# Paired up-projections in the feed-forward tail, with a matching weight-stream order, a new product order in the down-projection, and a wider epsilon tile

A Trainium2 kernel in Tile, reviewed for correctness before it was run.

## The reference

~~~python
import math
import jax, jax.numpy as jnp
from jax import lax
import numpy as np
D_MODEL = 2048
BATCH = 1
SEQ = 256
DEPTH = 1
DEC_BATCH = 8
DEC_SEQ = 4
PAST_LEN = 2048
PAGE_SIZE = 128
A_WIDTH = D_MODEL // 2
N_HEADS_A = 4
DV_A = A_WIDTH // N_HEADS_A
DK_A = DV_A // 2
B_WIDTH = D_MODEL - A_WIDTH
DK_B = 128
N_HEADS_B = B_WIDTH // DK_B
DV_B = B_WIDTH // N_HEADS_B
D_FF = 5504
CONV_W = 3
CHUNK = 64
EPS = 1e-5
ALPHA = (2 * DEPTH) ** 0.25
BETA = (8 * DEPTH) ** -0.25
PROJ_SIZES = (N_HEADS_A * DK_A, N_HEADS_A * DK_A, A_WIDTH, N_HEADS_A, N_HEADS_A, A_WIDTH,
              N_HEADS_B * DK_B, N_HEADS_B * DK_B, B_WIDTH, B_WIDTH)
D_IN = sum(PROJ_SIZES)
kernel_name = 'hymba_mlstm_hgrn2_convffn_deepnorm_adaln_step'
def _split(z, sizes):
    out = []
    start = 0
    for s in sizes:
        out.append(z[..., start:start + s])
        start += s
    return out
def layer_norm(x, g=None, b=None):
    xf = x.astype(jnp.float32)
    mu = jnp.mean(xf, axis=-1, keepdims=True)
    var = jnp.mean(jnp.square(xf - mu), axis=-1, keepdims=True)
    y = (xf - mu) * lax.rsqrt(var + EPS)
    if g is not None:
        y = y * g.astype(jnp.float32) + b.astype(jnp.float32)
    return y.astype(x.dtype)
def _head_rms(h, g):
    hn = h * lax.rsqrt(jnp.mean(jnp.square(h), axis=-1, keepdims=True) + EPS)
    return hn.reshape(h.shape[0], h.shape[1], -1) * g.astype(jnp.float32)
def _to_chunks(t, L):
    B, T, H, d = t.shape
    return t.reshape(B, T // L, L, H, d).transpose(1, 0, 3, 2, 4)
def _from_chunks(t):
    NC, B, H, L, d = t.shape
    return t.transpose(1, 0, 3, 2, 4).reshape(B, NC * L, H, d)
def _mlstm_chunk(carry, xs):
    C, n, m = carry
    q, k, v, logi, logf = xs
    L = q.shape[2]
    b = jnp.cumsum(logf, axis=-1)
    causal = jnp.tril(jnp.ones((L, L), dtype=bool))
    D = jnp.where(causal, b[..., :, None] - b[..., None, :] + logi[..., None, :], -jnp.inf)
    inter = b + m[..., None]
    m_t = jnp.maximum(inter, jnp.max(D, axis=-1))
    w_inter = jnp.exp(inter - m_t)
    S = jnp.einsum('bhtd,bhsd->bhts', q, k) * jnp.exp(D - m_t[..., None])
    num = w_inter[..., None] * jnp.einsum('bhtd,bhde->bhte', q, C) + jnp.einsum('bhts,bhse->bhte', S, v)
    den = w_inter * jnp.einsum('bhtd,bhd->bht', q, n) + jnp.sum(S, axis=-1)
    h = num / jnp.maximum(jnp.abs(den), jnp.exp(-m_t))[..., None]
    dec_end = b[..., -1:] - b + logi
    inter_end = b[..., -1] + m
    m_new = jnp.maximum(inter_end, jnp.max(dec_end, axis=-1))
    wk = jnp.exp(dec_end - m_new[..., None])
    sc = jnp.exp(inter_end - m_new)
    C_new = sc[..., None, None] * C + jnp.einsum('bhs,bhsd,bhse->bhde', wk, k, v)
    n_new = sc[..., None] * n + jnp.einsum('bhs,bhsd->bhd', wk, k)
    return (C_new, n_new, m_new), h
def _hgrn2_chunk(S, xs):
    q, k, logf, v = xs
    L = q.shape[2]
    b = jnp.cumsum(logf, axis=2)
    causal = jnp.tril(jnp.ones((L, L), dtype=bool))
    dec = jnp.where(causal[:, :, None], b[:, :, :, None, :] - b[:, :, None, :, :], -jnp.inf)
    A = jnp.einsum('bhtd,bhtsd,bhsd->bhts', q, jnp.exp(dec), k)
    o = jnp.einsum('bhtd,bhde->bhte', q * jnp.exp(b), S) + jnp.einsum('bhts,bhse->bhte', A, v)
    wk = k * jnp.exp(b[:, :, -1:] - b)
    S_new = jnp.exp(b[:, :, -1])[..., None] * S + jnp.einsum('bhsd,bhse->bhde', wk, v)
    return S_new, o
def _layer(x, c, C0, n0, m0, S0, buf0, lb, w_ada, b_ada, w_in, b_gate_a, norm_a, norm_b,
           w_out, ln1_g, ln1_b, w_up, conv_w, conv_b, w_down, ln2_g, ln2_b):
    B, T, _ = x.shape
    L = math.gcd(T, CHUNK)
    f32 = jnp.float32
    mod = jax.nn.silu(c) @ w_ada + b_ada
    sh1, sc1, g1, sh2, sc2, g2 = jnp.split(mod[:, None, :], 6, axis=-1)
    h = layer_norm(x) * (1 + sc1) + sh1
    z = (h @ w_in).astype(f32)
    qa, ka, va, ia, fa, oa, fb, qb, vb, gb = _split(z, PROJ_SIZES)
    qa = qa.reshape(B, T, N_HEADS_A, DK_A) * DK_A ** -0.5
    ka = ka.reshape(B, T, N_HEADS_A, DK_A)
    va = va.reshape(B, T, N_HEADS_A, DV_A)
    logi = ia + b_gate_a[0].astype(f32)
    logf = jax.nn.log_sigmoid(fa + b_gate_a[1].astype(f32))
    xs_a = (_to_chunks(qa, L), _to_chunks(ka, L), _to_chunks(va, L),
            _to_chunks(logi[..., None], L)[..., 0], _to_chunks(logf[..., None], L)[..., 0])
    (C1, n1, m1), ha = lax.scan(_mlstm_chunk, (C0.astype(f32), n0.astype(f32), m0.astype(f32)), xs_a)
    ya = _head_rms(_from_chunks(ha), norm_a) * jax.nn.sigmoid(oa)
    lbh = lb.astype(f32).reshape(N_HEADS_B, DK_B)
    fb = fb.reshape(B, T, N_HEADS_B, DK_B)
    logfb = jnp.log(lbh + (1 - lbh) * jax.nn.sigmoid(fb))
    kb = (1 - lbh) * jax.nn.sigmoid(-fb)
    qb = qb.reshape(B, T, N_HEADS_B, DK_B)
    vb = vb.reshape(B, T, N_HEADS_B, DV_B)
    xs_b = (_to_chunks(qb, L), _to_chunks(kb, L), _to_chunks(logfb, L), _to_chunks(vb, L))
    S1, hb = lax.scan(_hgrn2_chunk, S0.astype(f32), xs_b)
    yb = _head_rms(_from_chunks(hb), norm_b) * jax.nn.silu(gb)
    mix = jnp.concatenate([ya, yb], axis=-1).astype(x.dtype) @ w_out
    x1 = layer_norm(ALPHA * x + g1 * mix, ln1_g, ln1_b)
    h2 = layer_norm(x1) * (1 + sc2) + sh2
    a, u = jnp.split(h2 @ w_up, 2, axis=-1)
    ext = jnp.concatenate([buf0.astype(a.dtype), a], axis=1)
    conv = conv_b
    for j in range(CONV_W):
        conv = conv + conv_w[j] * ext[:, j:j + T]
    ff = (jax.nn.gelu(conv, approximate=False) * u) @ w_down
    x2 = layer_norm(ALPHA * x1 + g2 * ff, ln2_g, ln2_b)
    dt = x.dtype
    return x2, (C1.astype(dt), n1.astype(dt), m1.astype(dt), S1.astype(dt), ext[:, T:].astype(dt))
def setup_inputs(seed: int = 0) -> dict:
    key = jax.random.key(seed)
    ks = jax.random.split(key, 26)
    nrm = jax.random.normal
    f32 = jnp.float32
    d_inv = D_MODEL ** -0.5
    inp = {}
    inp['x_prompt'] = nrm(ks[0], (BATCH, SEQ, D_MODEL), f32)
    inp['x_sample'] = nrm(ks[1], (DEC_BATCH, DEC_SEQ, D_MODEL), f32)
    inp['state_mlstm_C'] = 0.5 * nrm(ks[2], (DEPTH, DEC_BATCH, N_HEADS_A, DK_A, DV_A), f32)
    inp['state_mlstm_n'] = nrm(ks[3], (DEPTH, DEC_BATCH, N_HEADS_A, DK_A), f32)
    inp['state_mlstm_m'] = 0.5 * nrm(ks[4], (DEPTH, DEC_BATCH, N_HEADS_A), f32)
    inp['state_hgrn_S'] = 0.5 * nrm(ks[5], (DEPTH, DEC_BATCH, N_HEADS_B, DK_B, DV_B), f32)
    inp['cache_ffn_conv'] = 0.7 * nrm(ks[6], (DEPTH, DEC_BATCH, CONV_W - 1, D_FF), f32)
    inp['c_prompt'] = nrm(ks[7], (BATCH, D_MODEL), f32)
    inp['c_sample'] = nrm(ks[8], (DEC_BATCH, D_MODEL), f32)
    inp['hgrn_lb_logits'] = 0.5 * nrm(ks[9], (DEPTH + 1, N_HEADS_B * DK_B), f32)
    inp['w_ada'] = 0.5 * d_inv * nrm(ks[10], (DEPTH, D_MODEL, 6 * D_MODEL), f32)
    inp['b_ada'] = 0.02 * nrm(ks[11], (DEPTH, 6 * D_MODEL), f32)
    inp['w_in'] = d_inv * nrm(ks[12], (DEPTH, D_MODEL, D_IN), f32)
    i_bias = 0.1 * nrm(ks[13], (DEPTH, 1, N_HEADS_A), f32)
    f_bias = 3.0 + 3.0 * jax.random.uniform(ks[14], (DEPTH, 1, N_HEADS_A), f32)
    inp['b_gate_a'] = jnp.concatenate([i_bias, f_bias], axis=1)
    inp['norm_a'] = 1.0 + 0.02 * nrm(ks[15], (DEPTH, A_WIDTH), f32)
    inp['norm_b'] = 1.0 + 0.02 * nrm(ks[16], (DEPTH, B_WIDTH), f32)
    inp['w_out'] = BETA * d_inv * nrm(ks[17], (DEPTH, D_MODEL, D_MODEL), f32)
    inp['ln1_g'] = 1.0 + 0.02 * nrm(ks[18], (DEPTH, D_MODEL), f32)
    inp['ln1_b'] = 0.02 * nrm(ks[19], (DEPTH, D_MODEL), f32)
    inp['w_up'] = BETA * d_inv * nrm(ks[20], (DEPTH, D_MODEL, 2 * D_FF), f32)
    inp['conv_w'] = CONV_W ** -0.5 * nrm(ks[21], (DEPTH, CONV_W, D_FF), f32)
    inp['conv_b'] = 0.02 * nrm(ks[22], (DEPTH, D_FF), f32)
    inp['w_down'] = BETA * D_FF ** -0.5 * nrm(ks[23], (DEPTH, D_FF, D_MODEL), f32)
    inp['ln2_g'] = 1.0 + 0.02 * nrm(ks[24], (DEPTH, D_MODEL), f32)
    inp['ln2_b'] = 0.02 * nrm(ks[25], (DEPTH, D_MODEL), f32)
    return inp
def reference(x_prompt, x_sample, state_mlstm_C, state_mlstm_n, state_mlstm_m, state_hgrn_S,
              cache_ffn_conv, c_prompt, c_sample, hgrn_lb_logits, w_ada, b_ada, w_in, b_gate_a,
              norm_a, norm_b, w_out, ln1_g, ln1_b, w_up, conv_w, conv_b, w_down, ln2_g, ln2_b):
    lb_all = jnp.cumsum(jax.nn.softmax(hgrn_lb_logits.astype(jnp.float32), axis=0), axis=0)
    Bp = x_prompt.shape[0]
    dt = x_prompt.dtype
    yp, ys = x_prompt, x_sample
    sp_list, ss_list = [], []
    for l in range(DEPTH):
        params = (lb_all[l], w_ada[l], b_ada[l], w_in[l], b_gate_a[l], norm_a[l], norm_b[l], w_out[l],
                  ln1_g[l], ln1_b[l], w_up[l], conv_w[l], conv_b[l], w_down[l], ln2_g[l], ln2_b[l])
        yp, sp = _layer(yp, c_prompt,
                        jnp.zeros((Bp, N_HEADS_A, DK_A, DV_A), dt), jnp.zeros((Bp, N_HEADS_A, DK_A), dt),
                        jnp.zeros((Bp, N_HEADS_A), dt), jnp.zeros((Bp, N_HEADS_B, DK_B, DV_B), dt),
                        jnp.zeros((Bp, CONV_W - 1, D_FF), dt), *params)
        ys, ss = _layer(ys, c_sample, state_mlstm_C[l], state_mlstm_n[l], state_mlstm_m[l],
                        state_hgrn_S[l], cache_ffn_conv[l], *params)
        sp_list.append(sp)
        ss_list.append(ss)
    C_p = jnp.stack([s[0] for s in sp_list])
    n_p = jnp.stack([s[1] for s in sp_list])
    m_p = jnp.stack([s[2] for s in sp_list])
    S_p = jnp.stack([s[3] for s in sp_list])
    conv_p = jnp.stack([s[4] for s in sp_list])
    C_s = jnp.stack([s[0] for s in ss_list])
    n_s = jnp.stack([s[1] for s in ss_list])
    m_s = jnp.stack([s[2] for s in ss_list])
    S_s = jnp.stack([s[3] for s in ss_list])
    conv_s = jnp.stack([s[4] for s in ss_list])
    return (yp, ys, C_p, n_p, m_p, S_p, conv_p, C_s, n_s, m_s, S_s, conv_s)
_first_inputs = setup_inputs
def setup_inputs(seed=0):
    import zlib
    import numpy as np
    out = dict(_first_inputs(seed))
    spreads = {}
    factors = {'cache_ffn_conv': 22.88,
     'norm_a': 200.0,
     'norm_b': 192.402,
     'ln1_g': 22.686,
     'ln1_b': 23.423,
     'conv_b': 200.0,
     'ln2_g': 22.24,
     'ln2_b': 21.746,
     'conv_w': 2.729}
    for name, (base, spread) in spreads.items():
        noise = np.random.default_rng([zlib.crc32(name.encode()), seed]).standard_normal(out[name].shape)
        drawn = base * np.exp(spread * noise) if base else spread * noise
        out[name] = __import__('jax').numpy.asarray(drawn.astype(out[name].dtype))
    for name, factor in factors.items():
        out[name] = (out[name] * factor).astype(out[name].dtype)
    return out
_narrow_inputs = setup_inputs
def setup_inputs(seed=0):
    out = dict(_narrow_inputs(seed))
    wider = {'norm_a': 4.92,
     'norm_b': 4.01,
     'ln1_g': 3.17,
     'ln1_b': 3.17,
     'conv_b': 6.07,
     'ln2_g': 3.14,
     'ln2_b': 3.14}
    for name, times in wider.items():
        mean = out[name].mean()
        out[name] = (mean + times * (out[name] - mean)).astype(out[name].dtype)
    return out
_drawn_inputs = setup_inputs
def setup_inputs(seed=0):
    import zlib
    import numpy as np
    out = dict(_drawn_inputs(seed))
    spreads = {}
    factors = {}
    for name, (base, spread) in spreads.items():
        noise = np.random.default_rng([zlib.crc32(name.encode()), seed]).standard_normal(out[name].shape)
        drawn = base * np.exp(spread * noise) if base else spread * noise
        out[name] = __import__('jax').numpy.asarray(drawn.astype(out[name].dtype))
    for name, factor in factors.items():
        out[name] = (out[name] * factor).astype(out[name].dtype)
    return out
~~~

## The kernel before

This version passed the check below.

Parts that the change does not touch are left out, as marked.

~~~python
from contextlib import ExitStack
import numpy as np
import concourse.bacc as bacc
import concourse.bass as bass
import concourse.tile as tile
from concourse import mybir
from concourse.bass_utils import run_bass_kernel_spmd
F32 = mybir.dt.float32
F32R = mybir.dt.float32r
U8 = mybir.dt.uint8
AF = mybir.ActivationFunctionType
ALU = mybir.AluOpType
PSUM = bass.MemoryType.PSUM
P = 128
D = 2048
KT = 16
TP = 256
NB = 8
TS = 4
T = TP + NB * TS
SP0 = T - P
HA, HB = 4, 8
DVA = 256
DFF = 5504
NF = DFF // P
EPS = 1e-5
ALPHA = 2.0 ** 0.25
BIG = 3.0e38
GK = 8
NT = 73
NL = 3
NH = 4
NR = 7
NQ = 5
NA = 4
NS = 4
RATE = 1.3
RA = 2
NPRE = 12
AD0 = 176
UNITS = (2, 2, 0, 4)
FILL = (2, 0, 2, 1, 2)
WIDTH = 3
SPACING = 5
KG = (2, 2, 4, 4, 4)
ADA_K = (2, 2, 2, 2, 4, 4)
NSPLIT = 28
NUP = 3
LEVELS = (1, 2, 4, 8, 16, 32, 64)
CHUNKS = (15, 14, 14)
PK = {}
# ... lines 52 to 56 left out
NPK = _o
CC = {}
TW = 96
# ... lines 60 to 63 left out
NCC = _o
def _constants():
# ... lines 66 to 78 left out
    put("i4", np.tile(np.eye(32, dtype=np.float32), (4, 1)))
    first = np.zeros(T, bool)
    first[TP::TS] = True
    rows = np.zeros((HA, 2, T), np.float32)
    rows[:, 0] = np.where(first, 0.0, 1.0)
    rows[:, 1] = np.where(first, -BIG, 0.0)
    lm = np.zeros((P, len(LEVELS), T // 2), np.float32)
    for i, m in enumerate(LEVELS):
# ... lines 87 to 89 left out
        lm[:, i, :P] = np.tile(pair(p[:, None], r[None, :]), (1, 2))
# ... lines 91 to 94 left out
WIN_ORDER = []
for _g in range(4):
    WIN_ORDER += [("a", _g), ("b", 2 * _g), ("b", 2 * _g + 1)]
Y_ORDER = [k for kind, h in WIN_ORDER for k in ((2 * h, 2 * h + 1) if kind == "a" else (8 + h,))]
O_QA, O_KA, O_VA, O_IA, O_FA, O_OA, O_FB, O_QB, O_VB, O_GB = (
# ... lines 100 to 110 left out
UNITS_ADA = _ada_units()
STEPS_ADA = [(u, g) for u, f in enumerate(UNITS_ADA) for g in range(2 * len(f))]
class K:
# ... lines 114 to 123 left out
    def tsc(self, out, a, s1, s2, op0, op1=None, eng=None):
        kw = {} if op1 is None else {"op1": op1}
        (eng or self.nc.vector).tensor_scalar(out=out, in0=a, scalar1=s1, scalar2=s2, op0=op0, **kw)
    def act(self, out, a, f, **kw):
# ... lines 128 to 130 left out
    def ps(self, w, tag="sd"):
        return self.psum.tile([P, w], F32, tag=tag, name=self.nm(tag), bufs={"mm": 2, "ad": 1, "sd": 5}[tag])
    def t288(self, dt=F32):
        return self.misc.tile([P, T], dt, tag="t", name=self.nm("t"), bufs=NT)
    def pk(self, name, j, n=1):
        a = PK[name][0] + j
        return self.pks[:, a:a + n]
    def cst(self, name, rows=P):
        a, b = CC[name]
        return self.cs[:rows, a:b]
    def split(self, src, hi=None, lo=None):
        hi = self.t288(F32R) if hi is None else hi
        lo = self.t288(F32R) if lo is None else lo
        self.nc.scalar.copy(hi, src)
        self.tt(lo, src, hi.bitcast(F32), ALU.subtract)
        return hi, lo
    def queue_weights(self):
        i, q = self.i, []
        for g, ks in enumerate(KG):
            if g == len(KG) - 1:
                q.append(i["w_gate"])
            q += [i[f"w_in_a{g}"][p] for p in range(NSPLIT * ks // GK)]
        for n in range(56 - NSPLIT):
            q += [i["w_in_b"][n][:, z * GK:(z + 1) * GK] for z in range(2)]
        q += [i["w_out_a"][n] for n in range(KT)]
        q += [i["w_out_b"][z, p] for z in range(2) for p in range(KT // 2)]
        q += [i["w_up_a"][g, p] for g in range(4) for p in range(NUP)]
        j = 0
        for c, nk in enumerate(CHUNKS):
            for n in range(2 * max(j, NUP), 2 * (j + nk)):
                q += [i["w_up_b"][n - 2 * NUP][:, z * GK:(z + 1) * GK] for z in range(2)]
            j += nk
            for n in range(KT):
                q += [i[f"w_down{c}"][n][:, :GK], i[f"w_down{c}"][n][:, GK:]]
        self.wq = q
        self.w_raw, self.w_hi, self.w_lo, self.w_used = [], [], [], 0
    def load_to(self, n):
        while len(self.w_raw) < min(n, len(self.wq)):
            src = self.wq[len(self.w_raw)]
            raw = self.wp.tile([P, 1024], F32, tag="raw", name=self.nm("raw"), bufs=NR)
            w = int(np.prod(src.shape[1:]))
            self.nc.sync.dma_start(raw[:, :w], src.rearrange("p a c -> p (a c)") if len(src.shape) == 3
                                   else src.rearrange("p a b c -> p (a b c)"))
            self.w_raw.append((raw, w))
    def high_to(self, n):
        while len(self.w_hi) < min(n, len(self.wq)):
            self.load_to(len(self.w_hi) + 1)
            raw, w = self.w_raw[len(self.w_hi)]
            hi = self.wp.tile([P, 1024], F32R, tag="whi", name=self.nm("whi"), bufs=NH)
            self.nc.scalar.copy(hi[:, :w], raw[:, :w])
            self.w_hi.append(hi)
    def low_to(self, n):
        while len(self.w_lo) < min(n, len(self.wq)):
            self.high_to(len(self.w_lo) + 1)
            (raw, w), hi = self.w_raw[len(self.w_lo)], self.w_hi[len(self.w_lo)]
            lo = self.wp.tile([P, 1024], F32R, tag="raw", name=self.nm("wlo"), bufs=NR)
            self.tt(lo[:, :w], raw[:, :w], hi[:, :w].bitcast(F32), ALU.subtract)
            self.w_lo.append(lo)
    def granule(self):
        n = self.w_used
        self.w_used += 1
        self.low_to(n + NL - 1)
        self.high_to(n + NH - 1)
        self.load_to(n + NQ)
        return self.w_hi[n], self.w_lo[n]
    def products(self, ps, hl, c0, xs, first, last, w=P):
        hi, lo = hl
        for q, (xh, xl) in enumerate(xs):
            c = slice(c0 + q * w, c0 + (q + 1) * w)
            self.mm(ps, hi[:, c], xh, first and q == 0, False)
            self.mm(ps, hi[:, c], xl, False, False)
            self.mm(ps, lo[:, c], xh, False, last and q == len(xs) - 1)
    def project(self, xs):
        ps = self.ps(T, "mm")
        for k in range(0, len(xs), GK):
            part = xs[k:k + GK]
            self.products(ps, self.granule(), 0, part, k == 0, k + GK >= len(xs))
            self.slot()
        return ps
    def tick(self):
        for g in list(self.bg):
            if next(g, self) is self:
                self.bg.remove(g)
    def slot(self):
        self.tick()
        self.credit += self.rate
        while self.credit >= 1.0:
            self.credit -= 1.0
            self.ada_step()
        self.since += 1
        for g in list(self.active):
            if next(g, self) is self:
                self.active.remove(g)
    def later(self, *fs):
        def run():
            for f in fs:
                f()
                yield
        self.bg.append(run())
    def settle(self):
        while self.bg:
            self.tick()
    def ada_load(self, n):
        while len(self.ad_raw) < min(n, len(STEPS_ADA)):
            s = len(self.ad_raw)
            ahead = 0 <= s - AD0 < NPRE
            if not ahead and s >= (self.ad_n if s < AD0 else max(self.ad_n, AD0 + NPRE)) + NA:
                break
            if ahead:
                raw = self.pre.tile([P, 1024], F32, tag="apre", name=self.nm("apre"), bufs=NPRE)
            else:
                raw = self.wp.tile([P, 1024], F32, tag="araw", name=self.nm("araw"), bufs=NA)
            self.nc.sync.dma_start(raw, self.i["w_ada"][s])
            self.ad_raw.append(raw)
    def ada_step(self):
# ... lines 246 to 251 left out
        w = 32 * len(UNITS_ADA[u])
        nk = 256 // w
        if g == 0:
            if self.ad_pend is not None and self.ad_pend[0]:
                next(self.ad_pend[1])
            self.ad_ps = self.ps(w, self.ad_tag if u % 2 else "ad")
        for z in range(nk):
            k = nk * g + z
            for q in range(4):
                c = (4 * z + q) * w
                self.mm(self.ad_ps[32 * q:32 * q + 32], self.csp[:, k, :], raw[:, c:c + w], k == 0, k == KT - 1)
        if k == KT - 1:
            self.ad_pend = [True, None]
            self.ad_pend[1] = self.ada_finish(u, self.ad_ps, self.ad_pend)
            self.bg.append(self.ad_pend[1])
    def ada_finish(self, u, ps, pend):
        f = UNITS_ADA[u]
        n = len(f)
        tr = self.misc.tile([P, 256], F32, tag="adsb", name=self.nm("adsb"), bufs=2)[:, :32 * n]
        self.nc.vector.transpose(out=tr, in_=ps)
        pend[0] = False
        tr = tr.rearrange("p (q r) -> p q r", r=32)[:, :, 0:9]
        while f:
            j, which = f[0], f[0] // KT
            m = sum(1 for x in f if x // KT == which)
            self.stt(self.mod[:, j:j + m, :], tr[:, :m], 1.0 if which in (1, 4) else 0.0,
                     self.pk("b_ada", j, m).unsqueeze(2).to_broadcast([P, m, 9]), ALU.add, ALU.add)
            f, tr = f[m:], tr[:, m:]
            if which == 1:
                for k in range(j - KT, j - KT + m):
                    self.bg.append(self.hidden(k))
        yield
    def mp(self, which, n):
# ... lines 285 to 288 left out
    def smp(ap):
        return ap[:, TP:T].rearrange("p (b t) -> p b t", t=TS)
    def rstd_of(self, v, pool=False):
        r, q = self.t288(), self.t288()
        self.act(r, v, AF.Ln)
# ... lines 294 to 308 left out
    def total(self, ps):
        sb = self.t288()
        self.nc.scalar.copy(sb, ps)
        out = self.ps(T)
        self.mm(out, self.ones, sb, True, True)
        return out
    def log1pexp(self, src):
        e = self.t288()
        self.act(e, src, AF.Abs)
        self.act(e, e, AF.Exp, scale=-1.0)
        self.act(e, e, AF.Ln, bias=1.0)
        return e
    def run(self):
        nc, tc, ctx, i = self.nc, self.tc, self.ctx, self.i
        self.misc = ctx.enter_context(tc.tile_pool(name="misc", bufs=1))
        self.wp = ctx.enter_context(tc.tile_pool(name="wp", bufs=1))
        self.psum = ctx.enter_context(tc.tile_pool(name="psum", bufs=1, space=PSUM))
        one = self.misc.tile
        self.cs = one([P, NCC], F32, name="cs")
        self.pks = one([P, NPK], F32, name="pks")
        self.mod = one([P, 96, 9], F32, name="mod")
        self.csp = one([P, KT, 32], F32, name="csp")
        self.lm = one([P, len(LEVELS), T // 2], U8, name="lm")
        self.ones = one([P, P], F32, name="ones")
        nc.gpsimd.memset(self.ones, 1.0)
        self.onesr = one([P, P], F32R, name="onesr")
        nc.gpsimd.tensor_copy(self.onesr, self.ones)
        self.eps = one([P, 1], F32, name="eps")
        nc.gpsimd.memset(self.eps, EPS)
        nc.scalar.preload_act_table_set("natural_log_exp_and_others")
        self.queue_weights()
        self.active, self.bg, self.since, self.credit, self.rate = [], [], 99, 0.0, 0.0
        self.ad_raw, self.ad_n, self.ad_pend, self.h = [], 0, None, []
        self.ad_stop, self.ad_tag = AD0 - 4, "sd"
        self.start()
        self.mixer()
        self.tail()
    def start(self):
        nc, i = self.nc, self.i
        ct = self.t288()[:, :KT * 9].rearrange("p (k c) -> p k c", c=9)
        nc.sync.dma_start(ct, i["ct"])
        xs = self.xs = [self.t288() for _ in range(KT)]
        for k in range(KT):
            nc.sync.dma_start(xs[k], i["xt"][:, k, :])
        self.ada_load(NA)
        a, b = CC["cap"][0], PK["b_ada"][1]
        nc.sync.dma_start(self.cs[:, :a], i["cst"][:, :a])
        nc.sync.dma_start(self.pks[:, :b], i["pk"][:, :b])
        nc.gpsimd.memset(self.csp, 0.0)
        e = self.t288()[:, :KT * 9].rearrange("p (k c) -> p k c", c=9)
        self.act(e, ct, AF.Abs)
        self.act(e, e, AF.Exp, scale=-1.0)
        self.act(e, e, AF.Ln, bias=1.0)
        self.stt(e, ct, 0.0, e, ALU.min, ALU.subtract)
        self.act(e, e, AF.Exp)
        self.tt(self.csp[:, :, 0:9], ct, e, ALU.mult)
        sm = self.ps(T)
        for k in range(KT):
            self.colsum(sm, xs[k], k, KT)
        mu = self.t288()
        self.tsc(mu, self.total(sm), 1.0 / (32 * D), None, ALU.mult)
# ... lines 370 to 372 left out
        for k in range(KT):
            self.tt(xs[k], xs[k], mu, ALU.subtract, eng=nc.gpsimd if k % 3 == 2 else None)
            s = self.t288()
            if k % 4 == 3:
                self.tt(s, xs[k], xs[k], ALU.mult)
            else:
                self.act(s, xs[k], AF.Square)
            self.colsum(sq, s, k, KT)
            if k % 4 == 1:
# ... lines 382 to 391 left out
        k0, done = 0, 0
        for g, ks in enumerate(KG[:-1]):
            while len(self.h) < k0 + ks:
                self.tick()
            nj = GK // ks
            for p in range(NSPLIT // nj):
                hl = self.granule()
                for j in range(nj):
                    ps = self.ps(T, "sd" if j % 2 else "mm")
                    self.products(ps, hl, j * ks * P, self.h[k0:k0 + ks], True, True)
                    self.tick()
                    self.bg.append(self.partial(self.z[nj * p + j], ps, g == 0))
                for _ in range(2 if done < 13 or done % 3 == 0 else 1):
                    self.ada_step()
                done += 1
            k0 += ks
        while len(self.h) < KT:
            self.tick()
    def partial(self, a, ps, first):
        if first:
            self.nc.scalar.copy(a, ps)
        else:
            self.tt(a, a, ps, ALU.add)
        yield
    def hidden(self, k):
        x = self.xs[k]
        hf = self.t288()
        self.tt(x, x, self.rx, ALU.mult)
# ... lines 420 to 424 left out
    def mixer(self):
        nc, i = self.nc, self.i
        self.y = [None] * KT
        with self.tc.tile_pool(name="side", bufs=1) as side:
            self.side = side
            self.qm = []
            for j in range(2):
                t = side.tile([P, NB, 32], F32, name=f"qm{j}")
# ... lines 433 to 438 left out
            lmf = side.tile([P, len(LEVELS), T // 2], F32, tag="km", name="lmf", bufs=1)
# ... lines 440 to 442 left out
            self.ad_tag = "ad"
            hl = self.granule()
            ps = self.ps(T, "mm")
            self.products(ps[:64], hl, 0, self.h, True, True, w=64)
            g = self.gates(ps)
            self.active.append(g)
# ... lines 449 to 451 left out
            def ready(t):
                have.append(t)
                kh, n = pend[0]
                if len(have) == n:
                    todo.append((self.mlstm if kh[0] == "a" else self.hgrn, kh[1], list(have)))
                    have.clear()
                    pend.pop(0)
            def feed():
                if todo and g not in self.active and len(self.active) < WIDTH and self.since >= SPACING:
                    f, h, zs = todo.pop(0)
                    self.active.append(f(h, zs))
                    self.since = 0
            for p in range(NSPLIT // 2):
                hl = self.granule()
                for j in range(2):
                    ps = self.ps(T, "mm")
                    self.products(ps, hl, j * 512, self.h[12:], True, True)
                    self.tick()
                    self.later(lambda a=self.z[2 * p + j], ps=ps: (self.tt(a, a, ps, ALU.add), ready(a)))
                feed()
                self.slot()
            self.rate = RATE
            slot = self.slot
            def fed():
                feed()
                slot()
            self.slot = fed
            for n in range(56 - NSPLIT):
                ps = self.project(self.h)
                a = self.t288()
                self.later(lambda a=a, ps=ps: (nc.scalar.copy(a, ps), ready(a)))
            self.r = []
            def residual(n):
                while len(self.r) < min(n, KT):
                    x = self.t288()
                    nc.sync.dma_start(x, i["xt"][:, len(self.r), :])
                    self.r.append(x)
            def first(x, ps, n):
                nc.scalar.mul(x, x, ALPHA)
                self.gated(x, ps, 2, n)
            for n in range(KT):
                residual(n + RA)
                ps = self.project([self.y[k] for k in Y_ORDER[:GK]])
                self.later(lambda x=self.r[n], ps=ps, n=n: first(x, ps, n))
            self.bg.append(self.constants())
            for p in range(KT // 2):
                hl = self.granule()
                for j in range(2):
                    ps = self.ps(T, "mm")
                    self.products(ps, hl, j * 512, [self.y[k] for k in Y_ORDER[8:12]], True, True)
                    self.tick()
                    self.later(lambda n=2 * p + j, ps=ps: self.gated(self.r[n], ps, 2, n))
                self.slot()
            while todo or self.active:
                self.slot()
            self.settle()
            self.slot = slot
    def hgrn_lb(self):
        side = self.side
        self.lb = side.tile([P, HB], F32, name="lb")
        self.lb1 = side.tile([P, HB], F32, name="lb1")
        m = side.tile([P, HB], F32, name="lbm")
        e = side.tile([P, 2 * HB], F32, name="lbe")
        self.tt(m, self.pk("lb", 0, HB), self.pk("lb", HB, HB), ALU.max)
        for q in range(2):
            self.tt(e[:, q * HB:(q + 1) * HB], self.pk("lb", q * HB, HB), m, ALU.subtract)
# ... lines 518 to 522 left out
    def gates(self, ps):
        nc, i, side = self.nc, self.i, self.side
        H = HA
        row = lambda: self.t288()[:H]
        bg = side.tile([64, 1], F32, name="bg")
        nc.gpsimd.dma_start(bg, i["bg"])
        m0 = side.tile([H, NB], F32, name="m0")
        nc.gpsimd.dma_start(m0, i["m0"])
# ... lines 531 to 533 left out
        rp = side.tile([H, T + 72], F32, name="rp")
        em = row()
        self.rows2 = rows2 = side.tile([64, 2 * T + 72], F32R, name="rows2")
        self.selr = side.tile([64, H], F32R, name="selr")
        nc.gpsimd.tensor_copy(self.selr, self.cst("i4", 64)[:, :H])
        self.tsc(rows2, self.cst("cap", 64)[:, 0:1].to_broadcast([64, 2 * T + 72]), 0.0, None, ALU.mult)
        logi, xf, e, u, L = row(), row(), row(), row(), row()
        self.tsc(logi, ps[0:H], bg[0:H], None, ALU.add)
        self.tsc(xf, ps[32:32 + H], bg[32:32 + H], None, ALU.add)
        self.act(e, xf, AF.Abs)
        self.act(e, e, AF.Exp, scale=-1.0)
# ... lines 545 to 557 left out
        nc.vector.tensor_copy(gm, g)
        self.tt(self.smp(gm)[:, :, 0], self.smp(g)[:, :, 0], m0, ALU.max)
        nc.vector.tensor_tensor_scan(out=M, data0=radd, data1=gm, initial=0.0, op0=ALU.add, op1=ALU.max)
        yield
        r4 = rp
# ... lines 563 to 575 left out
        mo = side.tile([H, 1 + NB], F32, name="mo")
# ... lines 577 to 581 left out
        tp = self.ps(5 * H)
        for q, t0 in enumerate((0, P, SP0)):
            nc.tensor.transpose(tp[:, H * q:H * q + H], g[:, t0:t0 + P], self.cst("ident")[:H, :H])
            if q < 2:
                nc.tensor.transpose(tp[:, H * (3 + q):H * (4 + q)], wk[:, t0:t0 + P], self.cst("ident")[:H, :H])
        yield
        for c, src in ((slice(0, T + 72), r4), (slice(T + 72, 2 * T + 72), em)):
            nc.scalar.copy(rows2[:H, c], src)
            self.tt(rows2[32:32 + H, c], src, rows2[:H, c].bitcast(F32), ALU.subtract)
        self.gt = side.tile([P, 5, H], F32, name="gt")
# ... lines 592 to 607 left out
    def copies(self, n):
        t = self.side.tile([P, 4, 32], F32, tag="tri", name=self.nm("tri"), bufs=5)
# ... lines 610 to 615 left out
    def stacked(self, tp, part):
        t = self.side.tile([96, P], F32R, tag="stk", name=self.nm("stk"), bufs=6)
# ... lines 618 to 621 left out
    def masked(self, t):
        vm = self.side.tile([96, NB, P], F32R, tag="km", name=self.nm("vm"), bufs=1)
# ... lines 624 to 636 left out
    def mlstm(self, h, z):
        nc, side = self.nc, self.side
        q, k, v0, v1, o0, o1 = z
        SC = float(P) ** -0.5
        c0 = side.tile([P, NB, DVA + 1], F32, tag="c0", name=self.nm("c0"), bufs=1)
        nc.sync.dma_start(c0, self.i["c0"][h])
        vs = side.tile([P, 3, DVA + 1], F32, tag="vsa", name=self.nm("vs"), bufs=1)
# ... lines 644 to 656 left out
        dm = side.tile([P, 432], F32, tag="s432", name=self.nm("dm"), bufs=NS)
# ... lines 658 to 662 left out
        sc = side.tile([P, NB], F32, tag="sc", name=self.nm("sc"), bufs=2)
# ... lines 664 to 678 left out
        kw = side.tile([P, 2, P], F32, tag="kw", name=self.nm("kw"), bufs=2)
# ... lines 680 to 710 left out
        co = side.tile([P, DVA + 1], F32, tag="co", name=self.nm("co"), bufs=1)
# ... lines 712 to 750 left out
        na = side.tile([P, 2 * NB], F32, tag="na", name=self.nm("na"), bufs=2)
# ... lines 752 to 770 left out
    def hgrn(self, h, z):
# ... lines 772 to 788 left out
        w1 = side.tile([P, 432], F32, tag="s432", name=self.nm("w1"), bufs=NS)
# ... lines 790 to 839 left out
        vs = side.tile([P, 3, P], F32, tag="vs", name=self.nm("vs"), bufs=WIDTH)
# ... lines 841 to 848 left out
        a = side.tile([P, 432], F32, tag="s432", name=self.nm("a"), bufs=NS)
# ... lines 850 to 855 left out
        eb = side.tile([P, 2, NB, TS], F32, tag="eb", name=self.nm("eb"), bufs=WIDTH)
# ... lines 857 to 859 left out
        s0 = side.tile([P, NB, P], F32, tag="s0", name=self.nm("s0"), bufs=2)
# ... lines 861 to 930 left out
        kwt = side.tile([P, 2, P], F32, tag="kw", name=self.nm("kwt"), bufs=2)
# ... lines 932 to 947 left out
        so = side.tile([P, P], F32, tag="so", name=self.nm("so"), bufs=1)
# ... lines 949 to 967 left out
    def side_t(self):
        return self.misc.tile([P, NB, TS], F32, tag="gt", name=self.nm("gt"), bufs=3)
    def moments(self, ws, wq, st):
# ... lines 971 to 988 left out
        while done < KT:
            for n, s in squared:
                q = slice(32 * (n % 4), 32 * (n % 4) + 32)
                self.mm(s1[q], ws(n), r[n], n < 4, n >= KT - 4)
                self.mm(s2[q], wq(n), s, n < 4, n >= KT - 4)
                done += 1
            squared = []
            while k < min(centred, st["ready"]) and len(squared) < 2:
                s = self.t288()
                self.act(s, r[k], AF.Square)
# ... lines 999 to 1009 left out
    def tiny(self):
        return self.misc.tile([TW, T // TW], F32, tag="tiny", name=self.nm("tiny"), bufs=24)
# ... lines 1012 to 1026 left out
    def kept(self, p, copy=None):
        t = self.t288()
        (copy or self.nc.scalar.copy)(t, p)
        return t
    def rsqrt(self, v, eps, between=None):
        r, q, o = self.tiny(), self.tiny(), self.tiny()
        self.act(r, v, AF.Ln, bias=eps[:TW])
        self.act(r, r, AF.Exp, scale=-0.5)
        if between:
            between()
        self.stt(q, v, eps[:TW], r, ALU.add, ALU.mult)
        self.stt(q, q, -0.5, r, ALU.mult, ALU.mult)
        self.stt(o, q, 1.5, r, ALU.add, ALU.mult)
# ... lines 1040 to 1046 left out
    def constants(self):
        nc, one = self.nc, self.misc.tile
        X = mybir.AxisListType.X
        g, b = self.pk("ln1_g", 0, KT), self.pk("ln1_b", 0, KT)
        self.bm, self.ba = one([P, KT], F32, name="bm"), one([P, KT], F32, name="ba")
        self.k4, self.kd = one([P, 4], F32, name="k4"), one([P, 4], F32, name="kd")
        self.ws = [self.t288()[:, :256].rearrange("p (k c) -> p k c", c=32) for _ in range(2)]
        self.wsq = [self.t288()[:, :256].rearrange("p (k c) -> p k c", c=32) for _ in range(2)]
# ... lines 1055 to 1086 left out
    def norms(self):
# ... lines 1088 to 1091 left out
        nc.vector.tensor_copy(c2, s2)
        self.low_to(self.w_used + NUP)
        a1, a3, a5, a6, a2, a4 = self.by_token((c1, self.k4), (c2, self.cst("i4")[:, :2]))
        def unit(n):
# ... lines 1096 to 1106 left out
        def between():
            self.tt(e4, a5, d, ALU.mult)
            self.tt(e4, a4, e4, ALU.subtract)
        r1 = self.rsqrt(v, self.eps, between)
        db = self.kept(dp)
        for k in range(3):
# ... lines 1113 to 1131 left out
        unit(UNITS[3])
        h2, ts, hf, hs = self.h2, {}, {}, {}
        def f2(k):
            t = ts[k] = self.t288()
# ... lines 1136 to 1144 left out
        def f4(k):
            hi = hs[k] = self.t288(F32R)
            nc.scalar.copy(hi, hf[k])
        def f5(k):
            hi, lo = hs.pop(k), self.t288(F32R)
            self.tt(lo, hf.pop(k), hi.bitcast(F32), ALU.subtract)
            h2.append((hi, lo))
        def f6(k):
            self.act(r[k], r[k], AF.Identity, scale=ALPHA, bias=self.ba[:, k:k + 1])
        ups = [self.ps(T, "sd" if n % 2 or n > 2 else "mm") for n in range(2 * NUP)]
        base = self.w_used
        todo = [(0, z, p) for z in range(2) for p in range(NUP)] + [(g, 2, p) for g in range(1, 4) for p in range(NUP)]
        def product():
            g, z, p = todo.pop(0)
            if z == 2:
                hl, k, nk = self.granule(), 4 * g, 4
            else:
                n = base + p
                hl, k, nk = (self.w_hi[n], self.w_lo[n]), 2 * z, 2
                self.w_used += z
            for j in range(2):
                self.products(ups[2 * p + j], hl, j * 512 + k % 4 * P, h2[k:k + nk], k == 0, k + nk == KT)
        for s in range(KT + 10):
            for f, k in ((f2, s), (f4, s - 1), (f3, s), (f5, s - 1), (f1, s + 2), (f6, s - 1), (f0, s + 3)):
                if 0 <= k < KT:
                    f(k)
            for _ in range(3 if todo and todo[0][0] == 0 else 1):
                if todo and len(h2) >= 4 * todo[0][0] + (4 if todo[0][1] else 2):
                    product()
            for _ in range(FILL[s] if s < len(FILL) else 0):
                self.ada_step()
            self.tick()
        assert not todo
        return ups
    def tail(self):
        nc, i, r = self.nc, self.i, self.r
        with self.tc.tile_pool(name="pre", bufs=1) as self.pre:
            self.ad_stop = 8 * 24
            st = {"ready": 0}
            pad = lambda ws: lambda n: ws[n // 8][:, n % 8, :]
            self.bg.append(self.moments(pad(self.ws), pad(self.wsq), st))
            for p in range(KT // 2):
                hl = self.granule()
                for j in range(2):
                    ps = self.ps(T, "mm")
                    self.products(ps, hl, j * 512, [self.y[k] for k in Y_ORDER[12:]], True, True)
                    self.tick()
                    self.bg.append(self.closing(2 * p + j, ps, 2, st))
                while self.ad_n < min(AD0, AD0 - 4 + 2 * p):
                    self.ada_step()
# ... lines 1195 to 1197 left out
            self.sums = st["sums"]
            self.h2 = h2 = []
            ups = self.norms()
        with self.tc.tile_pool(name="fin", bufs=1) as fin:
            self.rate = 0.5
            cache = fin.tile([P, NF, NB, 2], F32, name="cache")
            nc.gpsimd.dma_start(cache, i["cache"])
            co = fin.tile([P, NF, 18], F32, name="convo")
            W = TP + 6 * NB
            exts = []
            for j in range(3):
                e = fin.tile([P, W + 2], F32, name=f"ext{j}")
                nc.gpsimd.memset(e[:, 0:2], 0.0)
                exts.append(e)
            def convolve(j, pa, cv, wait=0):
                for _ in range(wait):
                    yield
                ext = exts[j % 3]
                se = ext[:, 2 + TP:].rearrange("p (b t) -> p b t", t=6)
                nc.gpsimd.tensor_copy(se[:, :, 0:2], cache[:, j])
                nc.scalar.copy(ext[:, 2:2 + TP], pa[:, :TP])
                nc.vector.tensor_copy(se[:, :, 2:6], self.smp(pa))
                yield
                self.tsc(cv, ext[:, 0:W], self.pk("conv_w", j), self.pk("conv_b", j), ALU.mult, ALU.add)
                self.stt(cv, ext[:, 1:1 + W], self.pk("conv_w", NF + j), cv, ALU.mult, ALU.add)
                self.stt(cv, ext[:, 2:2 + W], self.pk("conv_w", 2 * NF + j), cv, ALU.mult, ALU.add)
                nc.gpsimd.tensor_copy(co[:, j, 0:2], ext[:, TP:TP + 2])
                nc.gpsimd.tensor_copy(co[:, j, 2:18].rearrange("p (b t) -> p b t", t=2), se[:, :, 4:6])
                yield
                self.act(cv, cv, AF.Gelu)
            def gate(j, cv, pu, ff, wait=0):
                for _ in range(wait):
                    yield
                f = self.t288()
                self.tt(f[:, :TP], cv[:, :TP], pu[:, :TP], ALU.mult)
                cs = bass.AP(tensor=cv.tensor, offset=cv.offset + TP + 2, ap=[cv.ap[0], [6, NB], [1, TS]])
                self.tt(self.smp(f), cs, self.smp(pu), ALU.mult)
                yield
                ff[j] = (self.split(f, *(fin.tile([P, T], F32R, tag="ff", name=self.nm("ff"), bufs=31) for _ in range(2))))
            j0 = 0
            for ci, nk in enumerate(CHUNKS):
                ff = [None] * nk
                for j in range(j0, j0 + nk):
                    cv = fin.tile([P, W], F32, tag="cv", name=self.nm("cv"), bufs=3)
                    if j < NUP:
                        self.bg.append(convolve(j, ups[2 * j], cv, j))
                        self.bg.append(gate(j, cv, ups[2 * j + 1], ff, j + 3))
                        if j == 0:
                            self.tick()
                        continue
                    pa = self.project(h2)
                    self.bg.append(convolve(j, pa, cv))
                    pu = self.project(h2)
                    self.bg.append(gate(j - j0, cv, pu, ff))
                last = ci == len(CHUNKS) - 1
                if ci == 0:
                    while self.ad_n < 8 * 24:
                        self.ada_step()
                if last:
                    st = {"ready": 0}
                    one = lambda n: self.ones[:, :32]
                    self.bg.append(self.moments(one, one, st))
                for n in range(KT):
                    ps = self.ps(T, "mm")
                    self.products(ps, self.granule(), 0, ff[:GK], True, False)
                    self.slot()
                    if n == 0:
                        while None in ff:
                            self.tick()
                        if last:
                            nc.scalar.preload_act_table_set("natural_log_exp_and_others")
                    self.products(ps, self.granule(), 0, ff[GK:], False, True)
                    self.slot()
                    if last:
                        self.bg.append(self.closing(n, ps, 5, st))
                    else:
                        self.later(lambda n=n, ps=ps: self.gated(r[n], ps, 5, n))
                j0 += nk
            self.settle()
            nc.gpsimd.dma_start(self.o["conv"], co)
            c1, c2 = self.t288(), self.t288()
            nc.scalar.copy(c1, st["sums"][0])
            nc.vector.tensor_copy(c2, st["sums"][1])
            one = self.cst("i4")[:, :1]
            d, v = self.deviation(*self.by_token((c1, one), (c2, one)))
            rt = self.rsqrt(v, self.eps)
            rp = self.spread(rt)
            self.tt(d, d, rt, ALU.mult)
            dp = self.spread(d)
            rs, d = self.kept(rp), self.kept(dp)
            eng = [nc.gpsimd if k % 3 == 2 else nc.vector for k in range(KT)]
            def scale(k):
                self.tt(r[k], r[k], rs, ALU.mult, eng=eng[k])
            for k in range(3):
                scale(k)
            for k in range(KT):
                self.tt(r[k], r[k], d, ALU.subtract, eng=eng[k])
                if k + 3 < KT:
                    scale(k + 3)
                g, b = self.pk("ln2_g", k), self.pk("ln2_b", k)
                if k > 10 and k % 2:
                    self.tsc(r[k], r[k], g, b, ALU.mult, ALU.add)
                else:
                    self.act(r[k], r[k], AF.Identity, scale=g, bias=b)
                nc.sync.dma_start(self.o["y"][:, k, :], r[k])
# ... lines 1303 to 1311 left out
def prepare(inp):
# ... lines 1313 to 1326 left out
    k0 = 0
    for n, ks in enumerate(KG):
        nj = GK // ks
        arr[f"w_in_a{n}"] = np.ascontiguousarray(
            wt[:NSPLIT, :, k0:k0 + ks].reshape(NSPLIT // nj, nj, P, ks, P).transpose(0, 2, 1, 3, 4))
# ... lines 1332 to 1336 left out
    arr["w_gate"] = np.ascontiguousarray(wg.reshape(KT, P, 64).transpose(1, 0, 2))
    bg = np.zeros((64, 1), np.float32)
    bg[0:HA, 0] = g["b_gate_a"][0, 0]
    bg[32:32 + HA, 0] = g["b_gate_a"][0, 1]
    arr["bg"] = bg
    arr["m0"] = np.ascontiguousarray(g["state_mlstm_m"][0].T)
    wo = _tiles(g["w_out"][0].reshape(KT, P, D)[Y_ORDER].reshape(D, D), KT)
    arr["w_out_a"] = np.ascontiguousarray(wo[:, :, :GK])
    arr["w_out_b"] = np.ascontiguousarray(
        wo[:, :, GK:].reshape(KT // 2, 2, P, 2, 4, P).transpose(3, 0, 2, 1, 4, 5))
    wu = _tiles(g["w_up"][0], 2 * NF)
    wu = wu.reshape(2, NF, P, KT, P).transpose(1, 0, 2, 3, 4).reshape(2 * NF, P, KT, P)
    arr["w_up_a"] = np.ascontiguousarray(
        wu[:2 * NUP].reshape(NUP, 2, P, 4, 4, P).transpose(3, 0, 2, 1, 4, 5))
    arr["w_up_b"] = np.ascontiguousarray(wu[2 * NUP:])
    k0 = 0
    for c, nk in enumerate(CHUNKS):
        arr[f"w_down{c}"] = _tiles(g["w_down"][0][k0 * P:(k0 + nk) * P], KT)
        k0 += nk
    c0 = np.concatenate([g["state_mlstm_C"][0], g["state_mlstm_n"][0][..., None]], -1)
    arr["c0"] = np.ascontiguousarray(c0.transpose(1, 2, 0, 3))
# ... lines 1358 to 1374 left out
OUTS = {
# ... lines 1376 to 1378 left out
def build(arr):
    nc = bacc.Bacc("TRN2", target_bir_lowering=False, num_devices=1)
    i = {k: nc.dram_tensor(k, v.shape, mybir.dt.from_np(v.dtype), kind="ExternalInput").ap() for k, v in arr.items()}
    o = {k: nc.dram_tensor("o_" + k, s, F32, kind="ExternalOutput").ap() for k, s in OUTS.items()}
# ... lines 1383 to 1405 left out
~~~

## The change

The gate half and the value half of each feed-forward column block after the first three are now projected together, so that consecutive matmuls share a moving operand and alternate between two PSUM banks. The weight stream is reordered to deliver the two halves' granules side by side, and the pairs alternate between the "mm" and "sd" PSUM tags so that evacuating one pair overlaps the next. The down-projection issues its three split-precision products in a different order. The epsilon constant becomes the first column of a slightly larger tile.

~~~diff
--- before.py
+++ after.py
@@ -156,10 +156,10 @@
         q += [i["w_out_b"][z, p] for z in range(2) for p in range(KT // 2)]
         q += [i["w_up_a"][g, p] for g in range(4) for p in range(NUP)]
         j = 0
         for c, nk in enumerate(CHUNKS):
-            for n in range(2 * max(j, NUP), 2 * (j + nk)):
-                q += [i["w_up_b"][n - 2 * NUP][:, z * GK:(z + 1) * GK] for z in range(2)]
+            for n in range(max(j, NUP), j + nk):
+                q += [i["w_up_b"][2 * (n - NUP) + h][:, z * GK:(z + 1) * GK] for z in range(2) for h in range(2)]
             j += nk
             for n in range(KT):
                 q += [i[f"w_down{c}"][n][:, :GK], i[f"w_down{c}"][n][:, GK:]]
         self.wq = q
@@ -206,8 +206,31 @@
             part = xs[k:k + GK]
             self.products(ps, self.granule(), 0, part, k == 0, k + GK >= len(xs))
             self.slot()
         return ps
+    def products2(self, ps, hl, xs, first, last):
+        for q, (xh, xl) in enumerate(xs):
+            c = slice(q * P, (q + 1) * P)
+            for part, x, a, b in ((0, xh, first and q == 0, False), (0, xl, False, False),
+                                  (1, xh, False, last and q == len(xs) - 1)):
+                for p, w in zip(ps, hl):
+                    self.mm(p, w[part][:, c], x, a, b)
+    def project2(self, xs, tag):
+        ps = [self.ps(T, tag) for _ in range(2)]
+        for k in range(0, len(xs), GK):
+            part = xs[k:k + GK]
+            hl = [self.granule() for _ in range(2)]
+            self.products2(ps, hl, part, k == 0, k + GK >= len(xs))
+            self.slot()
+            self.slot()
+        return ps
+    def products_w(self, ps, hl, xs, first, last):
+        hi, lo = hl
+        for q, (xh, xl) in enumerate(xs):
+            c = slice(q * P, (q + 1) * P)
+            self.mm(ps, hi[:, c], xh, first and q == 0, False)
+            self.mm(ps, lo[:, c], xh, False, False)
+            self.mm(ps, hi[:, c], xl, False, last and q == len(xs) - 1)
     def tick(self):
         for g in list(self.bg):
             if next(g, self) is self:
                 self.bg.remove(g)
@@ -332,10 +355,11 @@
         self.ones = one([P, P], F32, name="ones")
         nc.gpsimd.memset(self.ones, 1.0)
         self.onesr = one([P, P], F32R, name="onesr")
         nc.gpsimd.tensor_copy(self.onesr, self.ones)
-        self.eps = one([P, 1], F32, name="eps")
+        self.eps = one([P, 17], F32, name="eps")
         nc.gpsimd.memset(self.eps, EPS)
+        self.eps = self.eps[:, :1]
         nc.scalar.preload_act_table_set("natural_log_exp_and_others")
         self.queue_weights()
         self.active, self.bg, self.since, self.credit, self.rate = [], [], 99, 0.0, 0.0
         self.ad_raw, self.ad_n, self.ad_pend, self.h = [], 0, None, []
@@ -1244,12 +1268,11 @@
                         self.bg.append(gate(j, cv, ups[2 * j + 1], ff, j + 3))
                         if j == 0:
                             self.tick()
                         continue
-                    pa = self.project(h2)
+                    pa, pu = self.project2(h2, "sd" if j % 2 else "mm")
                     self.bg.append(convolve(j, pa, cv))
-                    pu = self.project(h2)
-                    self.bg.append(gate(j - j0, cv, pu, ff))
+                    self.bg.append(gate(j - j0, cv, pu, ff, 2))
                 last = ci == len(CHUNKS) - 1
                 if ci == 0:
                     while self.ad_n < 8 * 24:
                         self.ada_step()
@@ -1258,16 +1281,16 @@
                     one = lambda n: self.ones[:, :32]
                     self.bg.append(self.moments(one, one, st))
                 for n in range(KT):
                     ps = self.ps(T, "mm")
-                    self.products(ps, self.granule(), 0, ff[:GK], True, False)
+                    self.products_w(ps, self.granule(), ff[:GK], True, False)
                     self.slot()
                     if n == 0:
                         while None in ff:
                             self.tick()
                         if last:
                             nc.scalar.preload_act_table_set("natural_log_exp_and_others")
-                    self.products(ps, self.granule(), 0, ff[GK:], False, True)
+                    self.products_w(ps, self.granule(), ff[GK:], False, True)
                     self.slot()
                     if last:
                         self.bg.append(self.closing(n, ps, 5, st))
                     else:
~~~

## The check

The check is the build for the chip, then a run in the instruction-level simulator with its race detector on. The run must end, and the outputs must be finite and agree with the reference within bounds. The ways it can end:

A. it passes
B. a data race: two accesses to the same memory (SBUF, PSUM or DRAM) that nothing orders, a PSUM bank conflict among them
C. a semaphore race: a wait that different increments can meet, or an increment or clear that is not ordered with a wait and can change what the wait sees
D. deadlock or hang: instructions wait on each other for ever, whether the build finds the cycle, the simulator stops, or the run times out
E. NaN or inf turns up in an output or on the way
F. wrong values: finite, but they differ from the reference by more than the check allows
G. a read of memory that was never written or still holds another tile's data, or an access out of bounds
H. the build refuses the kernel: no space, an operand or instruction that the hardware rules do not allow, or a check of the builder such as low-precision accumulation
I. the chip stops the program with an error

## The review, before the run

**Weight order.** The queue now yields, per `n`, `w_up_b[2 * (n - NUP) + h][:, z * GK:(z + 1) * GK]` in the order (z0,h0), (z0,h1), (z1,h0), (z1,h1). `project2` takes two granules per `k` block, so `zip(ps, hl)` pairs h=0 with `pa` and h=1 with `pu`. `prepare` transposes to `2*n + half`, which matches. The first chunk still has 12·4 = 48 entries, so the later `w_down` granules stay aligned.

**Accumulation.** `products2` starts each bank once (`first and q == 0`, part 0 with `xh`) and stops it once (part 1). The two groups lie in different banks, so neither start clears the other's bits. `products_w` also starts and stops once. Its slices reach at most column 1024, 896 or 768. Only the rounding order changes.

**Weight slots.** Before the matmuls of granules n and n+1, `high_to` has reached n+3. That makes four live `whi` tiles for `NH = 4`, and hi[n+3] needs only hi[n-1], whose matmuls come earlier. In the shared "raw" tag, lo[n+2] arrives while lo n, n+1 and raw n+2, n+3, n+4 live: 6 of 7. Even lo[n+3] ahead of the pair makes 7. There is no cycle.

**Generator order.** `gate(..., 2)` yields twice, and its body runs on the third tick. `convolve` emits its Gelu on that same tick and stands earlier in `bg`, so `cv` is written before it is read. Each `project2` gives four ticks, so `pa` and `pu` of trip j are read during trip j+1, before trip j+2 uses the same tag. `ext[j % 3]` and the three `cv` slots keep their old distance.

**Chunk ends.** The last j values are 14, 28 and 42, all even, so both banks of "mm" are held when down-projection n=0 begins. Its first write waits for `convolve` to read `pa`. That read is traced at the next slot and does not depend on the down matmul. `pu` is read inside `while None in ff`, before n=1. `ff[:GK]` is filled long before, and the final Gelu is still traced before the table preload.

**The tightest place: j=3.** It asks for two "sd" tiles. `ups[1]`, `ups[3]`, `ups[4]` and `ups[5]` hold four of the five, so the second tile must wait. The earliest releases are `convolve(2)` reading `ups[4]` and `gate(0)` reading `ups[1]`, both traced on the third tick, after the second block's granules and products.

If every engine kept strict code order, this would close a cycle. hi[n+4] on ScalarE waits for hi[n], which waits for matmuls behind the blocked bank, while the ScalarE copy of `ups[4]` sits behind hi[n+4].

Tile, however, fixes only the order of first writes within a tag and lets other ready work pass. The copies of `ups[4]` need only finished matmuls and a free `ext2`. Nothing they need depends on the blocked tile, so the slot comes free. This place deserves the least trust.

**Space.** Epsilon grows by 64 bytes per partition. Summing the visible tiles gives about 157 KB for `misc` and `wp` without `cs`, and about 52 KB for `side`. The Trainium skill's SBUF page puts the usable space near 208 KiB, so the margin after `cs` is small. It cannot be closed exactly because `NCC` is not shown. `NT = 73` suggests up to one 1152-byte tile of slack, of which 64 bytes is a small part.

**Epsilon use.** All 17 columns are set by the memset, and `self.eps[:, :1]` still gives `eps[:TW]` the shape [96,1].

**PSUM elsewhere.** "sd" pairs from j=5 on find their slots free. The last `moments` sums start after the j=41 pair is read. Bank overlap between engines is ordered by Tile, which tracks dependences.

Chances: A 86%, B 1%, C 1%, D 6%, E 0.5%, F 1.5%, G 0.5%, H 3%, I 0.5%.

Forecast: A.

## The result

The version deadlocked.

~~~text
DeadlockException: Deadlock detected!
Tile sd_1901_10094 (needed by I-10108, InstMatmult from kernel.py::130) is waiting for a slot of tag 'sd' of pool 'psum' (bufs=5); all of that tag's slots are held by sd_1776_9447, sd_1778_9449, sd_1779_9450, sd_1780_9451, sd_1900_10093.
Tile whi_1909_10170 (needed by I-10171, InstTensorCopy from kernel.py::180) is waiting for a slot of tag 'whi' of pool 'wp' (bufs=4); all of that tag's slots are held by whi_1891_10015, whi_1894_10045, whi_1903_10097, whi_1906_10103.
If the tiles on a line above must be live at the same time, raise bufs= for their tag or give some of them another tag.
  line 1425, in kernel: nc = build(arr)
  line 1406, in build: with tile.TileContext(nc) as tc:
~~~

## The repair

A later version passed the same check. Against the failing version:

~~~diff
--- before.py
+++ after.py
@@ -1263,19 +1263,22 @@
                 ff = [None] * nk
                 for j in range(j0, j0 + nk):
                     cv = fin.tile([P, W], F32, tag="cv", name=self.nm("cv"), bufs=3)
                     if j < NUP:
                         self.bg.append(convolve(j, ups[2 * j], cv, j))
                         self.bg.append(gate(j, cv, ups[2 * j + 1], ff, j + 3))
                         if j == 0:
                             self.tick()
                         continue
-                    pa, pu = self.project2(h2, "sd" if j % 2 else "mm")
+                    if j == NUP:
+                        self.tick()
+                        self.tick()
+                    pa, pu = self.project2(h2, "mm" if j % 2 else "sd")
                     self.bg.append(convolve(j, pa, cv))
                     self.bg.append(gate(j - j0, cv, pu, ff, 2))
                 last = ci == len(CHUNKS) - 1
                 if ci == 0:
                     while self.ad_n < 8 * 24:
                         self.ada_step()
                 if last:
                     st = {"ready": 0}
                     one = lambda n: self.ones[:, :32]
~~~

## Why

**The fault.** `project2` asks for both accumulators before any `slot()`, and `"sd" if j % 2 else "mm"` gives the first pair, j=3, the tag "sd". The first six up-projection tiles follow `"sd" if n % 2 or n > 2 else "mm"`, so `ups[1]`, `ups[3]`, `ups[4]` and `ups[5]` already hold four of the five "sd" slots. The message's five holders match: `sd_1776`, `sd_1778`, `sd_1779`, `sd_1780` and the pair's first tile `sd_1900`. The waiter is the second tile, `sd_1901`.

**Order in the code, from j=0.**
1. Tick 1 (`if j == 0`) reads `ups[0]`.
2. The j=3 pair is requested, then granules n and n+1 are taken. They create hi[n+2] and hi[n+3].
3. Block 1 follows. `products2` alternates banks, so its first matmul writes `sd_1900` and its second writes `sd_1901`. Counting ids on from `whi_1906_10103` (copy, raw tile, DMA, first matmul) makes I-10108 that second matmul.
4. Ticks 2 and 3 finish `convolve(0)` and read `ups[2]`. They read no "sd" tile of `ups`.
5. Granule n+2 creates hi[n+4], which needs the slot of hi[n]. Granule n+3 creates lo[n+4], which reads hi[n+4]. By names three apart per granule, with four `cv` and two `sd` names between, hi[n] is `whi_1891` and hi[n+4] is `whi_1909`.
6. Block 2 follows.
7. Only tick 4 reads `ups[1]` (in `gate(0)`) and `ups[4]` (in `convolve(2)`).

So the waiter I-10108 stands in step 3, and the reads that would free a slot stand in step 7. TensorE waits at I-10108 for a slot. ScalarE waits at I-10171 for hi[n], whose remaining matmuls stand behind I-10108. The ScalarE copy of `ups[4]` stands behind I-10171. The VectorE reads of `ups[1]` and `ups[4]` stand behind the subtraction for lo[n+4], which waits for hi[n+4]. The ring is closed. The subtraction lacks its data whatever the state of the "raw" slots, which fits its absence from the message.

**What it says about reordering.** Matmuls from hi[n] go only to `sd_1900`, which has its slot. If they could have passed I-10108, `whi_1891` would have been released. It is still held, so work that was free of the blocked tile was not moved past it here. Which rule in the scheduler decides that is not shown.

**The repair.** Swapping the tags makes j=3 take "mm". `ups[0]` was read on tick 1, and the two added `self.tick()` calls are ticks 2 and 3, so `ups[2]` is read before the pair is requested. The four slots inside j=3 are ticks 4 to 7, which read `ups[1]` and `ups[4]`, then `ups[3]`, then `ups[5]`. The "sd" tiles are therefore all read before j=4 asks for two. For the `ups` tiles every release now stands in code order before the request that needs its slot, so this cures the cycle rather than silencing the check. At j=15 and j=29 the pair still asks for two "mm" tiles before the last down-projection tile is read, but that read comes at the first slot, ahead of hi[n+4], so the same ring does not form there.

By the same count either half alone would break this ring, not run. With the swap only, `ups[2]` is read on tick 3, before hi[n+4]. With the ticks only, tick 4 falls on the first slot after block 1, also before hi[n+4].

**Following the message's hint.** PSUM has eight banks, and "mm" 2, "ad" 1 and "sd" 5 use them all, so a sixth "sd" slot has no bank. Raising `NH` also raises the look-ahead in `high_to(n + NH - 1)`, so granule n+2 would still ask for the slot of hi[n], not run.

**No part in it.** The epsilon tile, `products_w`, the order of `w_up_b` and the wait of 2 in `gate` remain in the version that passes.

## On a chip

The build stops, so no program reaches a chip. If the same order were emitted it would hang there too: the Trainium skill's PSUM page says ScalarE and VectorE queues are strict FIFO and matmuls run in program order, so the ring of waits could not open.

## The review in hindsight

The review named the cause and chose another letter. It picked j=3 as the place of least trust, counted four of five "sd" slots taken, placed the earliest releases on the third tick of the project, and wrote "If every engine kept strict code order, this would close a cycle."

The wrong step is the next one: "Tile, however, fixes only the order of first writes within a tag and lets other ready work pass", and from it "so the slot comes free". The review assumed that other work would be reordered, across the pair's 94 remaining matmuls and granules n+2 and n+3, with nothing in the code to secure it.

In its strict-order ring the review also traced only the ScalarE copy of `ups[4]`. The VectorE reads of `ups[1]` and `ups[4]` come after the subtraction for lo[n+4] in code order, and that needs the blocked hi[n+4]. The second way out was shut as well.

The older code offered a comparison. `project` asked for one "mm" tile at a time. `ups[0]` was read before the first request, and `ups[2]` on the second slot, before the second request. The change requested a tile ahead of the reads that free it, which was visible before any run.

## What to carry to other kernels

When a change requests several PSUM tiles at once or moves them to another tag, count that tag's live tiles at the request and check that the reads releasing enough slots stand earlier in the code. If a release stands later, follow each engine's code order from the blocked instruction to that read, including weight look-ahead that recycles slots held by the same matmuls. Where an engine's order is fixed, as in a `tc.manual_schedule()` region, do not count on the scheduler to lift the release past the blocked work; move the request or the reads, or change the tag.
